# Size of the shared activation slot pool in a full transformer-block kernel with hand-placed scheduling

A Trainium2 kernel in Tile, reviewed for correctness before it was run.

## The reference

~~~python
import jax, jax.numpy as jnp
from jax import lax
import numpy as np
D_MODEL = 2048
BATCH = 1
SEQ = 512
DEPTH = 1
HEAD_DIM = 64
A_HEADS = 8
A_WIDTH = A_HEADS * HEAD_DIM
DILATED_PAIRS = ((128, 1), (512, 4), (2048, 16))
B_WIDTH = 512
CONV_WIDTH = 31
C_Q_HEADS = 16
C_KV_HEADS = 2
C_WIDTH = C_Q_HEADS * HEAD_DIM
C_WINDOW = 128
MIX_WIDTH = A_WIDTH + B_WIDTH + C_WIDTH
IN_WIDTHS = (A_WIDTH, A_WIDTH, A_WIDTH,
             B_WIDTH, B_WIDTH,
             C_WIDTH, C_KV_HEADS * HEAD_DIM, C_KV_HEADS * HEAD_DIM)
IN_WIDTH = sum(IN_WIDTHS)
D_FF = -(-(8 * D_MODEL) // (3 * 256)) * 256
BLOCK = 128
EPS = 1e-6
kernel_name = "hybrid_dilated_conformer_swa_sink_block"
def _rms_norm(x, g):
    xf = x.astype(jnp.float32)
    y = xf * lax.rsqrt(jnp.mean(xf * xf, axis=-1, keepdims=True) + EPS)
    return (y * g.astype(jnp.float32)).astype(x.dtype)
def _layer_norm(x, g, b):
    xf = x.astype(jnp.float32)
    mu = jnp.mean(xf, axis=-1, keepdims=True)
    var = jnp.mean(jnp.square(xf - mu), axis=-1, keepdims=True)
    y = (xf - mu) * lax.rsqrt(var + EPS)
    return (y * g.astype(jnp.float32) + b.astype(jnp.float32)).astype(x.dtype)
def _band_attention(q, k, v, max_dist, sinks=None):
    N, L, Hq, hd = q.shape
    Hk = k.shape[2]
    G = Hq // Hk
    blk = min(BLOCK, L)
    nb = -(-L // blk)
    Lp = nb * blk
    C = blk + max_dist
    qb = jnp.pad(q, ((0, 0), (0, Lp - L), (0, 0), (0, 0))).reshape(N, nb, blk, Hk, G, hd)
    kp = jnp.pad(k, ((0, 0), (max_dist, Lp - L), (0, 0), (0, 0)))
    vp = jnp.pad(v, ((0, 0), (max_dist, Lp - L), (0, 0), (0, 0)))
    idx = jnp.arange(nb)[:, None] * blk + jnp.arange(C)[None, :]
    kb = kp[:, idx]
    vb = vp[:, idx]
    s = jnp.einsum('nbqhgd,nbkhd->nbhgqk', qb, kb,
                   preferred_element_type=jnp.float32) * (hd ** -0.5)
    qpos = jnp.arange(nb)[:, None] * blk + jnp.arange(blk)[None, :]
    kpos = idx - max_dist
    dist = qpos[:, :, None] - kpos[:, None, :]
    valid = (dist >= 0) & (dist <= max_dist) & (kpos[:, None, :] >= 0)
    s = jnp.where(valid[None, :, None, None], s, -jnp.inf)
    m = jnp.max(s, axis=-1)
    if sinks is not None:
        sk = sinks.astype(jnp.float32).reshape(Hk, G)[None, None, :, :, None]
        m = jnp.maximum(m, sk)
    p = jnp.exp(s - m[..., None])
    denom = jnp.sum(p, axis=-1)
    if sinks is not None:
        denom = denom + jnp.exp(sk - m)
    o = jnp.einsum('nbhgqk,nbkhd->nbqhgd', p, vb.astype(jnp.float32))
    denom_t = jnp.transpose(denom, (0, 1, 4, 2, 3))
    o = o / denom_t[..., None]
    lse = jnp.transpose(m, (0, 1, 4, 2, 3)) + jnp.log(denom_t)
    o = o.reshape(N, Lp, Hq, hd)[:, :L]
    lse = lse.reshape(N, Lp, Hq)[:, :L]
    return o, lse
def _dilated_mixture(q, k, v):
    B, S, H, hd = q.shape
    outs, lses = [], []
    for (w, d) in DILATED_PAIRS:
        def to_res(t):
            return t.reshape(B, S // d, d, H, hd).transpose(0, 2, 1, 3, 4).reshape(B * d, S // d, H, hd)
        o, lse = _band_attention(to_res(q), to_res(k), to_res(v), w // d)
        outs.append(o.reshape(B, d, S // d, H, hd).transpose(0, 2, 1, 3, 4).reshape(B, S, H, hd))
        lses.append(lse.reshape(B, d, S // d, H).transpose(0, 2, 1, 3).reshape(B, S, H))
    wts = jax.nn.softmax(jnp.stack(lses, axis=0), axis=0)
    return jnp.einsum('cbsh,cbshd->bshd', wts, jnp.stack(outs, axis=0))
def _conformer_conv(u, gate, conv_w, conv_b, ln_g, ln_b):
    h = u * jax.nn.sigmoid(gate)
    C = h.shape[-1]
    y = lax.conv_general_dilated(h, conv_w[:, None, :].astype(h.dtype), window_strides=(1,),
                                 padding=[(CONV_WIDTH - 1, 0)],
                                 dimension_numbers=('NWC', 'WIO', 'NWC'),
                                 feature_group_count=C)
    y = y + conv_b
    return jax.nn.silu(_layer_norm(y, ln_g, ln_b))
def setup_inputs(seed: int = 0) -> dict:
    key = jax.random.key(seed)
    ks = jax.random.split(key, 17)
    f32 = jnp.float32
    nrm = lambda k, shp: jax.random.normal(k, shp, dtype=f32)
    return {
        "x": nrm(ks[0], (BATCH, SEQ, D_MODEL)),
        "norm1_g": 1.0 + 0.02 * nrm(ks[1], (DEPTH, D_MODEL)),
        "w_in": nrm(ks[2], (DEPTH, D_MODEL, IN_WIDTH)) * D_MODEL ** -0.5,
        "a_q_g": 1.0 + 0.02 * nrm(ks[3], (DEPTH, HEAD_DIM)),
        "a_k_g": 1.0 + 0.02 * nrm(ks[4], (DEPTH, HEAD_DIM)),
        "conv_w": nrm(ks[5], (DEPTH, CONV_WIDTH, B_WIDTH)) * CONV_WIDTH ** -0.5,
        "conv_b": 0.02 * nrm(ks[6], (DEPTH, B_WIDTH)),
        "conv_ln_g": 1.0 + 0.02 * nrm(ks[7], (DEPTH, B_WIDTH)),
        "conv_ln_b": 0.02 * nrm(ks[8], (DEPTH, B_WIDTH)),
        "c_q_g": 1.0 + 0.02 * nrm(ks[9], (DEPTH, HEAD_DIM)),
        "c_k_g": 1.0 + 0.02 * nrm(ks[10], (DEPTH, HEAD_DIM)),
        "c_sinks": 0.5 * nrm(ks[11], (DEPTH, C_Q_HEADS)),
        "w_out": nrm(ks[12], (DEPTH, MIX_WIDTH, D_MODEL)) * MIX_WIDTH ** -0.5,
        "norm2_g": 1.0 + 0.02 * nrm(ks[13], (DEPTH, D_MODEL)),
        "w_gate": nrm(ks[14], (DEPTH, D_MODEL, D_FF)) * D_MODEL ** -0.5,
        "w_up": nrm(ks[15], (DEPTH, D_MODEL, D_FF)) * D_MODEL ** -0.5,
        "w_down": nrm(ks[16], (DEPTH, D_FF, D_MODEL)) * D_FF ** -0.5,
    }
def reference(x, norm1_g, w_in, a_q_g, a_k_g, conv_w, conv_b, conv_ln_g, conv_ln_b,
              c_q_g, c_k_g, c_sinks, w_out, norm2_g, w_gate, w_up, w_down):
    B, S, _ = x.shape
    splits = [int(s) for s in np.cumsum(IN_WIDTHS)[:-1]]
    for l in range(DEPTH):
        h = _rms_norm(x, norm1_g[l])
        proj = h @ w_in[l]
        aq, ak, av, bu, bg, cq, ck, cv = jnp.split(proj, splits, axis=-1)
        aq = _rms_norm(aq.reshape(B, S, A_HEADS, HEAD_DIM), a_q_g[l])
        ak = _rms_norm(ak.reshape(B, S, A_HEADS, HEAD_DIM), a_k_g[l])
        av = av.reshape(B, S, A_HEADS, HEAD_DIM)
        out_a = _dilated_mixture(aq, ak, av).reshape(B, S, A_WIDTH)
        out_b = _conformer_conv(bu, bg, conv_w[l], conv_b[l], conv_ln_g[l], conv_ln_b[l])
        cq = _rms_norm(cq.reshape(B, S, C_Q_HEADS, HEAD_DIM), c_q_g[l])
        ck = _rms_norm(ck.reshape(B, S, C_KV_HEADS, HEAD_DIM), c_k_g[l])
        cv = cv.reshape(B, S, C_KV_HEADS, HEAD_DIM)
        out_c, _ = _band_attention(cq, ck, cv, C_WINDOW - 1, sinks=c_sinks[l])
        out_c = out_c.reshape(B, S, C_WIDTH)
        mix = jnp.concatenate([out_a.astype(x.dtype), out_b.astype(x.dtype),
                               out_c.astype(x.dtype)], axis=-1)
        x = x + mix @ w_out[l]
        h2 = _rms_norm(x, norm2_g[l])
        x = x + (jax.nn.silu(h2 @ w_gate[l]) * (h2 @ w_up[l])) @ w_down[l]
    return x
_drawn_inputs = setup_inputs
def setup_inputs(seed=0):
    import zlib
    import numpy as np
    out = dict(_drawn_inputs(seed))
    spreads = {}
    factors = {'norm1_g': 6.191,
     'a_q_g': 8.0,
     'a_k_g': 8.0,
     'conv_b': 17.287,
     'conv_ln_g': 35.366,
     'conv_ln_b': 36.42,
     'c_q_g': 8.0,
     'c_k_g': 8.0,
     'c_sinks': 200.0,
     'norm2_g': 12.438}
    for name, (base, spread) in spreads.items():
        noise = np.random.default_rng([zlib.crc32(name.encode()), seed]).standard_normal(out[name].shape)
        drawn = base * np.exp(spread * noise) if base else spread * noise
        out[name] = __import__('jax').numpy.asarray(drawn.astype(out[name].dtype))
    for name, factor in factors.items():
        out[name] = (out[name] * factor).astype(out[name].dtype)
    return out
~~~

## The kernel before

This version deadlocked:

~~~text
DeadlockException: Deadlock detected!
Tile w52_2850 (needed by I-2851, InstDMACopy from kernel.py::143) is waiting for a slot of tag 'raw22a' of pool 'weights' (bufs=1); all of that tag's slots are held by w45_2377.
Tile c4pl01_2819 (needed by I-2820, InstTensorTensor from kernel.py::526) is waiting for a slot of tag 's' of pool 'slots' (bufs=66); all of that tag's slots are held by ak00_2758, ak01_2760, ak0h0_2809, ak0h1_2811, ak2h0_2538, ak2h1_2540, ak2l0_2539, ak2l1_2541, av00_2815, av01_2816, bias_a_113, bias_c_114, bu3_2170, c4e10_2701, c4e11_2737, c4ph01_2798, ckh0_870, ckh1_872, ckl0_871, ckl1_873, cv0_686, cv1_687, hh0_126, hh10_351, hh11_370, hh12_395, hh13_414, hh14_439, hh15_458, hh1_134, hh2_155, hh3_182, hh4_209, hh5_230, hh6_257, hh7_278, hh8_305, hh9_326, hl0_127, hl10_352, hl11_371, hl12_3 [cut]
If the tiles on a line above must be live at the same time, raise bufs= for their tag or give some of them another tag.
  line 933, in kernel: with tile.TileContext(nc) as tc:
~~~

~~~python
from collections import defaultdict
from contextlib import ExitStack
import concourse.bass as bass
import concourse.tile as tile
from concourse import mybir
from concourse._compat import with_exitstack
from concourse.masks import make_identity
F32 = mybir.dt.float32
F32R = mybir.dt.float32r
I32 = mybir.dt.int32
AF = mybir.ActivationFunctionType
ALU = mybir.AluOpType
P = 128
T = 512
NT = T // P
D = 2048
KT = D // P
HD = 64
HALF = (slice(0, HD), slice(HD, 2 * HD))
EPS = 1e-6
BIG = -1.0e30
NF = 44
F_CHUNKS = [4, 8, 8, 8, 8, 8]
N_IN = 30
HEAD4 = 4
TAPS = 31
NB = 4
OUT_ORDER = (list(range(16)), [n + o for n in range(8) for o in (0, 8)])
TAP_TICKS = 1.3
SQ, VD, TD, EV = 3, 4, 2, 1
C_TICKS = (1, 6, 2, 2, 2, 2, 5, 1, 3)
A_TICKS = (0, 8, 2, 1, 3, 1, 3, 1, 2)
PROJ = ("bu0 bg0 bu1 bg1 cv ck cq0 bu2 cq3 cq1 cq5 bu3 cq2 bg2 cq7 "
        "bg3 ak2 cq4 ak0 av0 cq6 aq0 ak1 av1 aq1 av2 aq2 ak3 av3 aq3").split()
ROWS = "c0 c1 c2 c4 c5 c3 c7 b2 a0 c6 b1 b0 a1 b3 a2 a3".split()
N_SLOTS = 66
RAW_PLAIN = "22b sb 21 22a 11 sa 12".split()
RAW_DOWN = "21 22a 11 sa 12 22b sb".split()
RAW_BUFS = 7
RAW_EARLY = 5
SPLIT_BUFS = 3
X_AHEAD = 8
SPLIT_AHEAD = 2
ORDER = (5, 1, 7, 6, 2, 4, 3)
TH = T // 2
NJ = KT // 2
C_G1, C_G2, C_CW, C_CB, C_LG, C_LB, C_QK, C_SINK, C_ALL = 0, 16, 32, 156, 160, 164, 168, 172, 188
class Ticks:
    def __init__(self):
        self.now = 0
        self.due = defaultdict(list)
    def after(self, n, fn, *args):
        self.due[self.now + n].append((fn, args))
    def tick(self):
        for fn, args in self.due.pop(self.now, []):
            fn(*args)
        self.now += 1
    def drain(self):
        while self.due:
            self.tick()
class Heads(dict):
    def __init__(self, shared):
        super().__init__()
        self.shared = shared
    def __missing__(self, key):
        return self.shared[key]
@with_exitstack
def kernel_body(ctx: ExitStack, tc: tile.TileContext, xT, wi, wo, wgu, wd, cst_in, outT):
    nc = tc.nc
    cp = ctx.enter_context(tc.tile_pool(name="consts", bufs=1))
    wp = ctx.enter_context(tc.tile_pool(name="weights", bufs=1))
    sp = ctx.enter_context(tc.tile_pool(name="slots", bufs=N_SLOTS))
    ctx.enter_context(tc.manual_schedule())
    psum = {}
    def open_banks(**pools):
        if psum:
            psum.pop("stack").close()
        psum["stack"] = ctx.enter_context(ExitStack())
        for name, bufs in pools.items():
            psum[name] = psum["stack"].enter_context(
                tc.tile_pool(name=f"{name}{len(pools)}", bufs=bufs, space=bass.MemoryType.PSUM))
    open_banks(banks=8)
    ticks = Ticks()
    def slot(name, dt=F32, cols=T):
        return sp.tile([P, cols], dt, name=name, tag="s")
    def bank(name, cols=T):
        return psum["banks"].tile([P, cols], F32, name=name, tag="b")
    units = [wi[0][:, :T], wi[0][:, T:]] + [wi[u] for u in range(1, 2 * N_IN)]
    units += [wo[2 * n + half] for half in range(2) for n in OUT_ORDER[half]]
    f_at = [sum(F_CHUNKS[:c]) for c in range(len(F_CHUNKS))]
    entries, works = [], []
    sums = defaultdict(list)
    raws, held = {}, {}
    def take(buf, key, n=1024):
        assert buf not in held
        held[buf] = key
        raws[key] = (wp.tile([P, 1024], F32, name=f"w{key}", tag=f"raw{buf}", bufs=1), n)
        return raws[key][0]
    def drop(key):
        for buf in [b for b, k in held.items() if k == key]:
            held.pop(buf)
        return raws.pop(key)
    for u, unit in enumerate(units):
        entries.append((RAW_PLAIN[u % RAW_BUFS], u, unit))
        works.append((u, True, nc.vector if u < 2 * N_IN + 1 else nc.gpsimd))
    def group(p, m):
        w = {f"{i + 1}{k + 1}": wgu[4 * (2 * p + i) + 2 * m + k] for i in range(2) for k in range(2)}
        key = {n: (n, p, m) for n in ("11", "12", "21", "22", "s")}
        for n in ("21", "22", "11", "12"):
            entries.append((n + "ab"[m] if n == "22" else n, key[n], w[n]))
        u = len(works)
        def add(to, a, b, last=None):
            def go():
                if to == a:
                    out = raws[key[to]][0]
                else:
                    out = take("s" + "ab"[m], key[to])
                nc.gpsimd.tensor_add(out, raws[key[a]][0], raws[key[b]][0])
                if last:
                    drop(key[last])
            return go
        sums[u - 4].append(add("s", "21", "22"))
        sums[u - 3].append(add("21", "21", "11"))
        sums[u].append(add("s", "s", "11", "11"))
        sums[u + 2].append(add("s", "s", "12"))
        works.extend((key[n], last, None) for n, last in (
            ("s", False), ("11", False), ("21", True), ("s", False), ("12", True), ("22", True), ("s", True)))
    for p in range(NF // 2):
        for m in range(2):
            group(p, m)
    for c, nf in enumerate(F_CHUNKS):
        for n in range(KT):
            o = f_at[c] * P * D + n * P * nf * P
            unit = bass.AP(tensor=wd.tensor, offset=wd.offset + o, ap=[[nf * P, P], [1, nf * P]])
            entries.append((RAW_DOWN[(c * KT + n) % RAW_BUFS], ("d", c, n), unit))
            works.append((("d", c, n), True, nc.gpsimd))
    splits = {}
    at = {"entry": 0, "split": 0, "use": 0}
    def pump(limit):
        while at["entry"] < len(entries) and len(raws) < limit and entries[at["entry"]][0] not in held:
            buf, key, part = entries[at["entry"]]
            n = part.shape[-1]
            nc.sync.dma_start(take(buf, key, n)[:, :n], part)
            at["entry"] += 1
    def split_up_to(i):
        while at["split"] <= min(i, len(works) - 1):
            key, last, eng = works[at["split"]]
            t, n = drop(key) if last else raws[key]
            u = at["split"]
            hi = wp.tile([P, 1024], F32R, name=f"wh{u}", tag="hi", bufs=SPLIT_BUFS)
            lo = wp.tile([P, 1024], F32R, name=f"wl{u}", tag="lo", bufs=SPLIT_BUFS)
            if eng or "high" not in psum:
                eng = eng or nc.vector
                nc.scalar.copy(hi[:, :n], t[:, :n])
                eng.tensor_sub(lo[:, :n], t[:, :n], hi[:, :n].bitcast(F32))
            else:
                near = psum["high"].tile([P, 1024], F32R, name=f"wn{u}", tag="h")
                nc.scalar.copy(near, t)
                nc.scalar.copy(hi, t)
                nc.vector.tensor_sub(lo, t, near.bitcast(F32))
            splits[u] = (hi, lo)
            at["split"] += 1
    def sums_now():
        for fn in sums.pop(at["use"], ()):
            fn()
    def next_unit():
        sums_now()
        u = at["use"]
        at["use"] += 1
        split_up_to(u + SPLIT_AHEAD)
        pump(RAW_EARLY if u < 20 else RAW_BUFS)
        return splits.pop(u)
    def mm3(out, wh, wl, xh, xl, start, stop):
        nc.tensor.matmul(out, wh, xh, start=start, stop=False)
        nc.tensor.matmul(out, wh, xl, start=False, stop=False)
        nc.tensor.matmul(out, wl, xh, start=False, stop=stop)
    cst = cp.tile([P, C_ALL], F32, name="cst")
    nc.scalar.dma_start(cst, cst_in)
    xs = []
    def load_first(k):
        x = slot(f"x{k}")
        nc.sync.dma_start(x, xT[k])
        xs.append(x)
    for k in range(X_AHEAD):
        load_first(k)
        u = k if k < 2 else k // 2 + 1
        if u < RAW_EARLY and (k < 2 or k % 2 == 0):
            pump(u + 1)
    nhalf = cp.tile([P, 8], F32, name="nhalf")
    nc.vector.memset(nhalf, -0.5)
    early = cp.tile([P, 1], F32, name="early")
    nc.scalar.activation(early, nhalf[:, :1], AF.Square)
    ident = cp.tile([P, P], F32, name="ident")
    make_identity(nc, ident)
    ones = cp.tile([P, 1], F32, name="ones")
    nc.vector.memset(ones, 1.0)
    bones = cp.tile([P, 2], F32, name="bones")
    nc.vector.memset(bones, 0.0)
    nc.vector.memset(bones[0:HD, 0:1], 1.0)
    nc.vector.memset(bones[HD:P, 1:2], 1.0)
    def col(i):
        return cst[:, i:i + 1]
    def stat_rows(out, src, rhs):
        for i in range(NT):
            nc.tensor.matmul(out[:, i], src[:, i * P:(i + 1) * P], rhs, start=True, stop=True)
    def spread(src4, name, b=None):
        b = bank(name) if b is None else b
        for i in range(NT):
            nc.tensor.transpose(b[:, i * P:(i + 1) * P], src4[:, i:i + 1].to_broadcast([P, P]), ident)
        return b
    def small(name, cols=NT):
        return cp.tile([P, cols], F32, name=name, tag="small", bufs=24)
    mult_a = slot("mult_a")
    bias_a = slot("bias_a")
    bias_c = slot("bias_c", cols=2 * P)
    gqk = cp.tile([P, 2], F32, name="gqk")
    nsink = cp.tile([P, 16], F32, name="nsink")
    di = slot("di", I32)
    nc.gpsimd.iota(di, pattern=[[-1, T]], base=3 * P, channel_multiplier=1)
    di2 = slot("di2", I32)
    nc.gpsimd.iota(di2[:, :2 * P], pattern=[[-1, 2 * P]], base=P, channel_multiplier=1)
    def masks():
        df, m4, r = slot("df"), slot("m4", I32), slot("r")
        nc.vector.tensor_copy(df, di)
        nc.vector.tensor_single_scalar(m4, di, 3, op=ALU.bitwise_and)
        nc.vector.tensor_scalar(r, m4, 0.0, None, op0=ALU.is_equal)
        nc.vector.scalar_tensor_tensor(mult_a, df, 128.0, r, op0=ALU.is_le, op1=ALU.add)
        nc.vector.tensor_single_scalar(m4, di, 15, op=ALU.bitwise_and)
        nc.vector.tensor_scalar(r, m4, 0.0, None, op0=ALU.is_equal)
        nc.vector.tensor_add(mult_a, mult_a, r)
        nc.vector.scalar_tensor_tensor(mult_a, df, 0.0, mult_a, op0=ALU.is_ge, op1=ALU.mult)
        nc.vector.tensor_scalar(bias_a, mult_a, 0.0, BIG, op0=ALU.is_equal, op1=ALU.mult)
        nc.vector.tensor_copy(df[:, :2 * P], di2[:, :2 * P])
        nc.vector.tensor_scalar(r[:, :2 * P], df[:, :2 * P], 127.0, None, op0=ALU.is_le)
        nc.vector.scalar_tensor_tensor(r[:, :2 * P], df[:, :2 * P], 0.0, r[:, :2 * P], op0=ALU.is_ge, op1=ALU.mult)
        nc.vector.tensor_scalar(bias_c, r[:, :2 * P], 0.0, BIG, op0=ALU.is_equal, op1=ALU.mult)
        for i in range(2):
            nc.vector.scalar_tensor_tensor(gqk[:, i:i + 1], col(C_QK + 2 * i), 8.0, col(C_QK + 2 * i + 1),
                                           op0=ALU.mult, op1=ALU.mult)
        nc.vector.tensor_scalar(nsink, cst[:, C_SINK:C_SINK + 16], -1.0, None, op0=ALU.mult)
    h_hi, h_lo = [], []
    ssum = slot("ssum")
    def scaled(x, g, tag, k):
        hi, lo = slot(f"{tag}h{k}", F32R), slot(f"{tag}l{k}", F32R)
        nc.scalar.activation(hi, x, AF.Copy, scale=g)
        nc.vector.scalar_tensor_tensor(lo, x, g, hi.bitcast(F32), op0=ALU.mult, op1=ALU.subtract)
        return hi, lo
    def add_square(acc, x, k, tag):
        if k == 0:
            nc.scalar.activation(acc, x, AF.Square)
        else:
            sq = slot(f"{tag}{k}")
            nc.scalar.activation(sq, x, AF.Square)
            nc.vector.tensor_add(acc, acc, sq)
    def token_scale(acc, n, name, b=None):
        b = bank(name, NT) if b is None else b
        stat_rows(b[:, :, None], acc, ones)
        v, r = small(name + "v"), small(name + "r")
        nc.vector.tensor_scalar(v, b, 1.0 / n, EPS, op0=ALU.mult, op1=ALU.add)
        nc.gpsimd.tensor_tensor(r, v, nhalf[:, :NT], op=ALU.pow)
        return v, r
    g4 = [bank(f"in{j}") for j in range(HEAD4)]
    h_hl = {}
    for k in range(2):
        h_hl[k] = scaled(xs[k], col(C_G1 + k), "h", k)
        split_up_to(k)
    pump(RAW_EARLY)
    add_square(ssum, xs[0], 0, "sq")
    for k in range(KT):
        if k < 2 or k % 2 == 0:
            wh, wl = next_unit()
            o = 0
        if k + X_AHEAD < KT:
            load_first(k + X_AHEAD)
        if k + 2 < KT:
            h_hl[k + 2] = scaled(xs[k + 2], col(C_G1 + k + 2), "h", k + 2)
        if k + 1 < KT:
            add_square(ssum, xs[k + 1], k + 1, "sq")
        hi, lo = h_hl.pop(k)
        h_hi.append(hi)
        h_lo.append(lo)
        for j in range(HEAD4):
            mm3(g4[j], wh[:, o:o + P], wl[:, o:o + P], hi, lo, k == 0, k == KT - 1)
            o += P
    xs = None
    c64 = cp.tile([P, NT], F32, name="c64")
    r1b = slot("r1b")
    v1, r1 = token_scale(ssum, D, "n1")
    nc.vector.tensor_scalar(c64, v1, HD * EPS, None, op0=ALU.mult)
    masks()
    def project(name):
        b = bank(name)
        for half in range(2):
            wh, wl = next_unit()
            for kk in range(8):
                k = 8 * half + kk
                s = slice(kk * P, (kk + 1) * P)
                mm3(b, wh[:, s], wl[:, s], h_hi[k], h_lo[k], k == 0, k == KT - 1)
                if kk % 2 == 1:
                    ticks.tick()
        return b
    def spread_r1():
        b = spread(r1, "r1s")
        nc.scalar.copy(r1b, b)
    hconv, yconv = {}, {}
    def glu(j, bu, bg):
        t = slot(f"bg{j}")
        nc.vector.tensor_mul(t, bg, r1b)
        nc.scalar.activation(t, t, AF.Sigmoid)
        u = slot(f"bu{j}")
        nc.vector.tensor_mul(u, bu, r1b)
        nc.gpsimd.tensor_mul(u, u, t)
        hconv[j] = u
    def tap(j, i):
        w = TAPS - 1 - i
        c = col(C_CW + j * TAPS + w)
        if i == 0:
            yconv[j] = slot(f"y{j}")
            nc.vector.tensor_scalar(yconv[j], hconv[j], c, col(C_CB + j), op0=ALU.mult, op1=ALU.add)
        else:
            nc.vector.scalar_tensor_tensor(yconv[j][:, i:], hconv[j][:, :T - i], c, yconv[j][:, i:],
                                           op0=ALU.mult, op1=ALU.add)
        if i == TAPS - 1:
            hconv.pop(j)
    ln = {}
    def ln_sum():
        s = slot("lns")
        nc.vector.tensor_add(s, yconv[0], yconv[1])
        nc.vector.tensor_add(s, s, yconv[2])
        nc.vector.tensor_add(s, s, yconv[3])
        ln["s"] = s
    def ln_mean():
        b = bank("lnm", NT)
        stat_rows(b[:, :, None], ln.pop("s"), ones)
        ln["mu"] = small("mu")
        nc.vector.tensor_scalar(ln["mu"], b, 1.0 / 512, None, op0=ALU.mult)
    def ln_center():
        b = spread(ln["mu"], "mus")
        for j in range(NB):
            nc.vector.tensor_sub(yconv[j], yconv[j], b)
    def ln_square():
        ln["s"] = slot("lnv")
        for j in range(NB):
            add_square(ln["s"], yconv[j], j, "lq")
    def ln_var():
        ln["r"] = token_scale(ln.pop("s"), 512, "lv")[1]
    def ln_out(mix):
        b = spread(ln["r"], "lrs")
        for j in range(NB):
            nc.vector.tensor_mul(yconv[j], yconv[j], b)
        for j in range(NB):
            nc.scalar.activation(yconv[j], yconv[j], AF.Silu, bias=col(C_LB + j), scale=col(C_LG + j))
            mix[f"b{j}"] = yconv[j]
    def head_scales(b, name, then):
        raw = slot(name + "raw")
        nc.scalar.copy(raw, b)
        def flip():
            b2 = bank(name + "f")
            for i in range(NT):
                nc.tensor.transpose(b2[:, i * P:(i + 1) * P], raw[:, i * P:(i + 1) * P], ident)
            ticks.after(1, square, b2)
        def square(b2):
            sq = slot(name + "sq")
            nc.scalar.activation(sq, b2, AF.Square)
            ticks.after(1, total, sq)
        def total(sq):
            v = cp.tile([P, NT, 2], F32, name=name + "v", tag="hsv", bufs=3)
            nc.vector.tensor_reduce(v.rearrange("p a b -> p (a b)"), sq.rearrange("p (a b) -> p a b", b=HD),
                                    axis=mybir.AxisListType.X, op=ALU.add)
            nc.vector.tensor_add(v, v, c64[:, :, None].to_broadcast([P, NT, 2]))
            ticks.after(1, power, v)
        def power(v):
            r = cp.tile([P, NT, 2], F32, name=name + "r", tag="hsr", bufs=4)
            nc.gpsimd.tensor_tensor(r, v, nhalf.rearrange("p (a b) -> p a b", b=2), op=ALU.pow)
            then(r)
        ticks.after(SQ, flip)
        return raw
    def do_q(box, b, name):
        def then(r):
            box["rq"] = r
        raw = head_scales(b, name, then)
        box["q at"] = ticks.now + SQ + 4
        q = box["q"] = [slot(f"{name}{h}", F32R) for h in range(2)]
        def high():
            for h in range(2):
                nc.scalar.copy(q[h][HALF[h]], raw[HALF[h]])
            ticks.after(1, low)
        def low():
            for h in range(2):
                nc.vector.tensor_sub(q[h][HALF[1 - h]], raw[HALF[h]], q[h][HALF[h]].bitcast(F32))
        ticks.after(1, high)
    def do_k(box, b, name, gi):
        def then(r):
            ticks.after(2, widen, r)
        raw = head_scales(b, name, then)
        box["k at"] = ticks.now + SQ + TD + 10
        both = []
        def widen(r):
            wide = slot(name + "wide")
            nc.scalar.copy(wide.rearrange("p (a b c) -> p a b c", a=NT, b=2),
                           r[:, :, :, None].to_broadcast([P, NT, 2, HD]))
            ticks.after(1, flip, wide)
        def flip(wide):
            b2 = bank(name + "t")
            for i in range(NT):
                nc.tensor.transpose(b2[:, i * P:(i + 1) * P], wide[:, i * P:(i + 1) * P], ident)
            ticks.after(1, scale, b2)
        def scale(b2):
            for h in range(2):
                both.append(slot(f"{name}{h}"))
                nc.vector.scalar_tensor_tensor(both[h][HALF[h]], raw[HALF[h]], gqk[HALF[h], gi:gi + 1], b2[HALF[h]],
                                               op0=ALU.mult, op1=ALU.mult)
            ticks.after(1, twin)
        def twin():
            for h in range(2):
                nc.sync.dma_start(both[h][HALF[1 - h]], both[h][HALF[h]])
            ticks.after(TD, high)
        def high():
            box["k"] = [(slot(f"{name}h{h}", F32R), slot(f"{name}l{h}", F32R)) for h in range(2)]
            for h in range(2):
                nc.scalar.copy(box["k"][h][0], both[h])
            ticks.after(1, low)
        def low():
            for h, (hi, lo) in enumerate(box["k"]):
                nc.vector.tensor_sub(lo, both[h], hi.bitcast(F32))
    def do_v(box, b, name):
        vs = slot(name + "s")
        nc.vector.tensor_mul(vs, b, r1b)
        def flip():
            b2 = bank(name + "t")
            for i in range(NT):
                nc.tensor.transpose(b2[:, i * P:(i + 1) * P], vs[:, i * P:(i + 1) * P], ident)
            ticks.after(1, high, b2.rearrange("p (a b c) -> p a b c", a=NT, b=2))
        def high(src):
            box["v"] = [slot(f"{name}{h}", F32R).rearrange("p (a b c) -> p a b c", a=NT, b=2) for h in range(2)]
            for h in range(2):
                nc.scalar.copy(box["v"][h][:, :, h], src[:, :, h])
            ticks.after(1, low, src)
        def low(src):
            for h, v in enumerate(box["v"]):
                nc.vector.tensor_sub(v[:, :, 1 - h], src[:, :, h], v[:, :, h].bitcast(F32))
        box["v at"] = ticks.now + VD + 3
        ticks.after(VD, flip)
    UNITS = {
        "c": [[(0, 0, 128, 0), (1, 0, 256, 128)], [(2, 128, 256, 0), (3, 256, 256, 256)]],
        "a": [[(0, 0, 128, 0), (1, 0, 256, 128)], [(2, 0, 384, 0)], [(3, 0, 512, 0)]],
    }
    TBANKS = {
        "c": [[(0, 0, 1), (1, 1, 2)], [(2, 2, 3), (3, 3, 3)]],
        "a": [[(0, 0, 3)], [(1, 1, 3), (3, 3, 3)], [(2, 2, 3)]],
    }
    head_at = [0]
    def attention(kind, box, mix, mi, heads):
        ready, every, step, s1, sx, s2, fl, ev, we = C_TICKS if kind == "c" else A_TICKS
        name = mi
        us = UNITS[kind]
        mask = bias_c if kind == "c" else bias_a
        mw = mask.shape[-1]
        st = {}
        def head(h):
            es = {}
            d = cp.tile([P, 4, NT], F32, name=f"{name}d{h}", tag="soft", bufs=6)
            mx, nm, den, rd = (d[:, i] for i in range(4))
            banks = {}
            def scores(u):
                q = box["q"][h]
                kh, kl = box["k"][h]
                b = banks[u] = bank(f"{name}s{h}{u}")
                for i, k0, n, o in us[u]:
                    qs, ks = slice(i * P, (i + 1) * P), slice(k0, k0 + n)
                    nc.tensor.matmul(b[:, o:o + n], q[:, qs], kh[:, ks], start=True, stop=False)
                    nc.tensor.matmul(b[:, o:o + n], q[:, qs], kl[:, ks], start=False, stop=True)
            def top(u):
                b, rq = banks[u], box["rq"]
                s = slice(us[u][0][0], us[u][-1][0] + 1)
                for i, k0, n, o in reversed(us[u]):
                    nc.vector.tensor_tensor_reduce(b[:, o:o + n], b[:, o:o + n], mask[:, mw - n:],
                                                   op0=ALU.add, op1=ALU.max, scale=1.0, scalar=-3.0e38,
                                                   accum_out=mx[:, i:i + 1])
                nc.vector.scalar_tensor_tensor(nm[:, s], mx[:, s], -1.0, rq[:, s, h], op0=ALU.mult, op1=ALU.mult)
                if kind == "c":
                    nc.vector.tensor_scalar(nm[:, s], nm[:, s], nsink[:, heads[h]:heads[h] + 1], None, op0=ALU.min)
            def exps(u):
                b, rq = banks.pop(u), box["rq"]
                e = es[u] = slot(f"{name}e{h}{u}")
                s = slice(us[u][0][0], us[u][-1][0] + 1)
                for i, k0, n, o in us[u]:
                    acc = dict(accum_out=den[:, i:i + 1]) if kind == "c" else {}
                    nc.scalar.activation(e[:, o:o + n], b[:, o:o + n], AF.Exp, bias=nm[:, i:i + 1],
                                         scale=rq[:, i, h:h + 1], **acc)
                if kind == "c":
                    nc.scalar.activation(mx[:, s], nm[:, s], AF.Exp, bias=col(C_SINK + heads[h]))
            def norm(u):
                e = es[u]
                s = slice(us[u][0][0], us[u][-1][0] + 1)
                if kind == "c":
                    nc.vector.tensor_add(den[:, s], den[:, s], mx[:, s])
                else:
                    for i, k0, n, o in us[u]:
                        nc.vector.scalar_tensor_tensor(e[:, o:o + n], e[:, o:o + n], 1.0, mult_a[:, T - n:],
                                                       op0=ALU.mult, op1=ALU.mult, accum_out=den[:, i:i + 1])
                nc.vector.reciprocal(rd[:, s], den[:, s])
                for i, k0, n, o in us[u]:
                    nc.vector.tensor_scalar(e[:, o:o + n], e[:, o:o + n], rd[:, i:i + 1], None, op0=ALU.mult)
            ph, pl = {}, {}
            def block(i, j):
                for u, un in enumerate(us):
                    for ii, k0, n, o in un:
                        if ii == i:
                            f = o + j * P - k0
                            return es[u][:, f:f + P]
            def flip(t):
                b = bank(f"{name}t{h}{t}")
                o = 0
                for j, i0, i1 in TBANKS[kind][t]:
                    for i in range(i0, i1 + 1):
                        nc.tensor.transpose(b[:, o:o + P], block(i, j), ident)
                        o += P
                ticks.after(ev, high, t, b, o)
            def high(t, b, o):
                ph[t] = slot(f"{name}ph{h}{t}", F32R)
                nc.scalar.copy(ph[t][:, :o], b[:, :o])
                ticks.after(EV, low, t, b, o)
            def low(t, b, o):
                pl[t] = slot(f"{name}pl{h}{t}", F32R)
                nc.vector.tensor_sub(pl[t][:, :o], b[:, :o], ph[t][:, :o].bitcast(F32))
            def weigh():
                b = bank(f"{name}o{h}")
                vals = box["v"][h]
                first = True
                for t, tb in enumerate(TBANKS[kind]):
                    o = 0
                    for j, i0, i1 in tb:
                        n = (i1 + 1 - i0) * P
                        out = b[:, i0 * P:(i1 + 1) * P]
                        v = vals[:, j].rearrange("p a b -> p (a b)")
                        last = t == len(TBANKS[kind]) - 1 and j == tb[-1][0]
                        nc.tensor.matmul(out, v, ph[t][:, o:o + n], start=first, stop=False, skip_group_check=True)
                        nc.tensor.matmul(out, v, pl[t][:, o:o + n], start=False, stop=last, skip_group_check=True)
                        first = False
                        o += n
                ticks.after(1, out_high, b)
            def out_high(b):
                if h == 0:
                    st["mix"] = slot(f"mix_{mi}")
                nc.scalar.copy(st["mix"][HALF[h]], b[HALF[1 - h]])
                ticks.after(EV, out_rows, b)
            def out_rows(b):
                m = st["mix"]
                nc.vector.tensor_add(m[HALF[h]], m[HALF[h]], b[HALF[h]])
                if h == 1:
                    mix[mi] = m
                    if late:
                        ticks.after(1, split_mix, mi)
            at_v = (len(us) - 1) * step + s1 + sx + s2 + fl + len(TBANKS[kind]) - 1 + ev + EV + we
            t0 = max(ticks.now + ready, head_at[0], box["q at"] - s1, box["k at"], box["v at"] - at_v)
            head_at[0] = t0 + every
            t0 -= ticks.now
            for u in range(len(us)):
                tu = t0 + u * step
                ticks.after(tu, scores, u)
                ticks.after(tu + s1, top, u)
                ticks.after(tu + s1 + sx, exps, u)
                ticks.after(tu + s1 + sx + s2, norm, u)
            for t in range(len(TBANKS[kind])):
                ticks.after(t0 + (len(us) - 1) * step + s1 + sx + s2 + fl + t, flip, t)
            ticks.after(t0 + at_v, weigh)
        head(0)
        head(1)
    mix, late = {}, []
    m_hi, m_lo = {}, {}
    def split_mix(name):
        if name not in m_hi:
            m = mix.pop(name)
            hi, lo = slot(f"mh_{name}", F32R), slot(f"ml_{name}", F32R)
            nc.scalar.copy(hi, m)
            nc.vector.tensor_sub(lo, m, hi.bitcast(F32))
            m_hi[name], m_lo[name] = hi, lo
    ticks.after(1, spread_r1)
    ticks.after(2, glu, 0, g4[0], g4[1])
    ticks.after(2, glu, 1, g4[2], g4[3])
    g4 = None
    taps = [(j, i) for j in range(NB) for i in range(TAPS)]
    for n, (j, i) in enumerate(taps):
        ticks.after(3 + int(n * TAP_TICKS), tap, j, i)
    t_ln = 4 + int(len(taps) * TAP_TICKS)
    ticks.after(t_ln, ln_sum)
    ticks.after(t_ln + 2, ln_mean)
    ticks.after(t_ln + 4, ln_center)
    ticks.after(t_ln + 6, ln_square)
    ticks.after(t_ln + 9, ln_var)
    ticks.after(t_ln + 12, ln_out, mix)
    shared = {}
    boxes = {"c": shared}
    part = {}
    for name in PROJ[HEAD4:]:
        kind, what, j = name[0], name[1], name[2:]
        if name == PROJ[-1]:
            for n, row in enumerate(ROWS[:2]):
                ticks.after(4 + n, split_mix, row)
        b = project(name)
        if kind == "b":
            part[what + j] = b
            if what == "g":
                ticks.after(0, glu, int(j), part.pop("u" + j), part.pop("g" + j))
            continue
        if kind == "c":
            box = Heads(shared) if j else shared
        else:
            box = boxes.setdefault(j, {})
        if what == "k":
            do_k(box, b, name, 1 if kind == "c" else 0)
        elif what == "v":
            do_v(box, b, name)
        else:
            do_q(box, b, name)
        if what == "q":
            if kind == "a":
                boxes.pop(j)
            attention(kind, box, mix, kind + j, (int(j), int(j) + 8) if kind == "c" else None)
    b = box = boxes = shared = None
    x2 = {}
    ssum2 = slot("ssum2")
    xr = {}
    def load_x(i):
        if i < KT:
            n = OUT_ORDER[0][i]
            xr[n] = slot(f"xr{n}")
            nc.sync.dma_start(xr[n], xT[n])
    ops = {}
    x2d = {n: tc.dram_tile([P, T], F32, name=f"x2d{n}") for n in range(KT)}
    def halves(t):
        return t[:, :TH], t[:, TH:]
    def operand(q, j, src):
        t = ops[q, j] = slot(f"h{q}_{j}", F32R)
        hi, lo = halves(t)
        nc.scalar.copy(hi, src)
        nc.vector.tensor_sub(lo, src, hi.bitcast(F32))
    def h2_of(j):
        h = []
        for n in (j, j + NJ):
            t = slot(f"h2_{n}")
            nc.scalar.activation(t, x2.pop(n), AF.Copy, scale=col(C_G2 + n))
            h.append(t)
        (h11, h12), (h21, h22) = halves(h[0]), halves(h[1])
        ta, tb = slot(f"ta{j}"), slot(f"tb{j}")
        (n1, n3), (n2, n4) = halves(ta), halves(tb)
        nc.vector.tensor_sub(n1, h11, h12)
        nc.vector.tensor_sub(n3, h12, h22)
        nc.vector.tensor_sub(n2, n3, h11)
        nc.vector.tensor_add(n4, n2, h21)
        for q, src in ((5, n1), (1, h11), (7, n3), (6, n2), (2, h21), (4, n4), (3, h22)):
            operand(q, j, src)
    def residual(n, b, half):
        if half == 0:
            t = x2[n] = xr.pop(n)
            nc.vector.tensor_add(t, t, b)
            return
        t = x2[n]
        nc.vector.tensor_add(t, t, b)
        nc.sync.dma_start(x2d[n], t)
        add_square(ssum2, t, n, "sr")
        if n >= NJ:
            h2_of(n - NJ)
    def split_rows(k):
        for name in ROWS[k:k + 3]:
            if name in mix:
                split_mix(name)
    load_x(0)
    load_x(1)
    late.append(True)
    for half in range(2):
        for i, n in enumerate(OUT_ORDER[half]):
            if half == 1 and i == 2:
                ticks.drain()
                b = None
                open_banks(banks=4, high=2)
            b = bank(f"o{half}_{n}")
            wh, wl = next_unit()
            for kk in range(8):
                k = 8 * half + kk
                row = ROWS[k]
                while row not in m_hi and row not in mix:
                    ticks.tick()
                split_rows(k)
                s = slice(kk * P, (kk + 1) * P)
                mm3(b, wh[:, s], wl[:, s], m_hi[row], m_lo[row], kk == 0, kk == 7)
                if kk % 4 == 3 or i == 0:
                    ticks.tick()
            ticks.after(0, residual, n, b, half)
            if half == 0:
                load_x(i + 2)
        for row in ROWS[8 * half:8 * half + 8]:
            if half == 0:
                m_hi.pop(row), m_lo.pop(row)
    ticks.drain()
    m_hi = m_lo = r1b = mult_a = bias_a = bias_c = None
    r2b = cp.tile([P, 3 * TH], F32, name="r2b")
    R_12, R_21, R_1, R_2 = r2b[:, :T], r2b[:, TH:], r2b[:, :TH], r2b[:, TH:T]
    n2 = {}
    outs = [bank(f"out{i}") for i in range(4)]
    def norm2a():
        n2["r"] = token_scale(ssum2, D, "n2", outs[3][:, :NT])[1]
    def norm2b():
        b = spread(n2["r"], "r2s", outs[3])
        nc.scalar.copy(R_12, b)
        nc.scalar.copy(r2b[:, T:], b[:, :TH])
    ad = {f: tc.dram_tile([P, T], F32, name=f"ad{f}") for f in range(NF)}
    evacs = [[]]
    def evac():
        for fn, *args in evacs.pop(0) if evacs else ():
            fn(*args)
    def later(n, fn, *args):
        while len(evacs) <= n:
            evacs.append([])
        evacs[n].append((fn, *args))
    class Block:
        def __init__(self, p, m, gate):
            self.p, self.gate, self.name = p, gate, f"{'gu'[m]}{p}"
            self.banks = dict(zip((5, 1, 7, 6), outs if m == 0 else (outs[3], outs[1], outs[2], outs[0])))
            self.banks.update({3: self.banks[5], 4: self.banks[7], 2: self.banks[1]})
        def multiply(self, q, w, js):
            wh, wl = w
            b = self.banks[q]
            for j in js:
                x = ops[q, j]
                s = slice(j * P, (j + 1) * P)
                nc.tensor.matmul(b, wh[:, s], x, start=j == 0 and q in (5, 1, 6, 7), stop=False, skip_group_check=True)
                nc.tensor.matmul(b[:, TH:], wl[:, s], x[:, :TH], start=False, stop=j == NJ - 1, skip_group_check=True)
            if js[-1] == NJ - 1:
                later(0, self.done, q)
        def done(self, q):
            main, rest = halves(self.banks[q])
            add, sub = nc.vector.tensor_add, nc.vector.tensor_sub
            def both(out):
                nc.vector.tensor_reduce(out, self.banks[q].rearrange("p (a b) -> p b a", a=2),
                                        axis=mybir.AxisListType.X, op=ALU.add)
            if q == 1:
                self.u = slot(f"{self.name}u")
                self.u1, self.u2 = halves(self.u)
                both(self.u1)
            elif q == 7:
                self.l, self.r = slot(f"{self.name}l"), slot(f"{self.name}r")
                c22 = self.r[:, :TH]
                both(c22)
                for part in halves(self.banks[5]):
                    sub(c22, c22, part)
            elif q == 6:
                add(self.u2, self.u1, main)
                add(self.u2, self.u2, rest)
                c22 = self.r[:, :TH]
                nc.gpsimd.tensor_sub(c22, c22, self.u2)
            elif q == 2:
                both(self.r[:, TH:])
                nc.gpsimd.tensor_mul(self.r, self.r, self.gate.r if self.gate else R_21)
                if not self.gate:
                    self.finish(self.r)
            elif q == 4:
                c21 = self.l[:, TH:]
                sub(c21, main, self.u2)
                add(c21, c21, rest)
            elif q == 3:
                c12 = self.l[:, :TH]
                add(c12, main, self.u2)
                add(c12, c12, rest)
                self.u = self.u1 = self.u2 = None
                nc.gpsimd.tensor_mul(self.l, self.l, self.gate.l if self.gate else R_21)
                if not self.gate:
                    self.finish(self.l)
                else:
                    later(0, self.keep)
        def finish(self, t):
            later(0, nc.scalar.activation, t, t, AF.Silu)
            later(1, nc.gpsimd.tensor_mul, t, t, R_21)
        def keep(self):
            f = 2 * self.p
            (c12, c21), (c22, c11) = halves(self.l), halves(self.r)
            for (a, b), (one, two) in (((f, 0), (c11, c12)), ((f + 1, 0), (c21, c22))):
                nc.sync.dma_start(ad[a][:, :TH], one)
                nc.sync.dma_start(ad[a][:, TH:], two)
            self.l = self.r = self.gate = None
    raw_a, act = {}, {}
    def load_a(f):
        if f < NF:
            raw_a[f] = slot(f"a{f}")
            nc.sync.dma_start(raw_a[f], ad[f])
    def split_a(f):
        if f < NF:
            t = raw_a.pop(f)
            act[f] = (slot(f"ah{f}", F32R), slot(f"al{f}", F32R))
            nc.scalar.copy(act[f][0], t)
            nc.vector.tensor_sub(act[f][1], t, act[f][0].bitcast(F32))
    EARLY = 6
    for p in range(NF // 2):
        gate = None
        for m in range(2):
            blk = Block(p, m, gate)
            early_w = []
            for i, q in enumerate(ORDER):
                sums_now()
                evac()
                w = next_unit()
                if p == m == 0 and i < 2:
                    blk.multiply(q, w, range(EARLY))
                    early_w.append((q, w))
                    if i == 1:
                        for q, w in early_w:
                            blk.multiply(q, w, range(EARLY, NJ))
                else:
                    blk.multiply(q, w, range(NJ))
                if p == m == 0 and i == 2:
                    norm2b()
                if p == m == 0 and i == 1:
                    norm2a()
                if p == NF // 2 - 1 and m == 1:
                    for k in [k for k in ops if k[0] == q]:
                        ops.pop(k)
                    if i >= 2:
                        if i > 2:
                            for f in (2 * i - 6, 2 * i - 5):
                                split_a(f)
                        for f in (2 * i - 4, 2 * i - 3):
                            load_a(f)
            gate = blk
    blk = gate = None
    while evacs:
        evac()
    outs = None
    y = {}
    last_c = len(F_CHUNKS) - 1
    def load_x2(n):
        if n < KT:
            y[n] = slot(f"y{n}")
            nc.sync.dma_start(y[n], x2d[n])
    def add(c, n, b, cols=slice(0, T)):
        nc.vector.tensor_add(y[n][:, cols], y[n][:, cols], b[:, cols])
        if c == last_c:
            (nc.scalar if n == KT - 1 and cols.start == 0 else nc.sync).dma_start(outT[n][:, cols], y[n][:, cols])
    for c in range(len(F_CHUNKS)):
        fs = list(range(f_at[c], f_at[c] + F_CHUNKS[c]))
        for f in fs:
            if f not in act:
                if f not in raw_a:
                    load_a(f)
                split_a(f)
        following = list(range(fs[-1] + 1, fs[-1] + 1 + (F_CHUNKS[c + 1] if c < last_c else 0)))
        for n in range(KT):
            evac()
            if c == 0:
                load_x2(n)
            wh, wl = next_unit()
            for cols in ([slice(0, TH), slice(TH, T)] if c == last_c and n == KT - 1 else [slice(0, T)]):
                b = bank(f"d{c}_{n}_{cols.start}")
                for kk, f in enumerate(fs):
                    s = slice(kk * P, (kk + 1) * P)
                    hi, lo = act[f]
                    mm3(b[:, cols], wh[:, s], wl[:, s], hi[:, cols], lo[:, cols], kk == 0, kk == len(fs) - 1)
                if c == last_c and n == KT - 1:
                    add(c, n, b, cols)
                else:
                    later(0, add, c, n, b)
            if n % 2 == 1 and n // 2 < len(following):
                load_a(following[n // 2])
            if n % 2 == 1 and 0 < n // 2 <= len(following):
                split_a(following[n // 2 - 1])
        for f in fs:
            act.pop(f)
    while evacs:
        evac()
    ticks.drain()
def _layout(i):
    import numpy as np
    f = {k: np.asarray(v) for k, v in i.items()}
    x = f["x"][0]
    xT = np.ascontiguousarray(x.T).reshape(KT, P, T)
    w = f["w_in"][0].reshape(KT, P, -1)
    at = {"a": {"q": 0, "k": 512, "v": 1024}, "b": {"u": 1536, "g": 2048}, "c": {"k": 3584, "v": 3712}}
    tiles = []
    for name in PROJ:
        kind, what, j = name[0], name[1], int(name[2:] or 0)
        if kind + what == "cq":
            o = 2560 + HD * j
            tiles.append([*range(o, o + HD), *range(o + 8 * HD, o + 9 * HD)])
        else:
            o = at[kind][what] + P * j
            tiles.append(range(o, o + P))
    cols = np.concatenate([np.asarray(list(t)) for t in tiles])
    w = w[:, :, cols].reshape(KT, P, N_IN, P)
    head = w[:, :, :HEAD4].reshape(8, 2, P, HEAD4, P).transpose(0, 2, 1, 3, 4).reshape(8, P, 1024)
    rest = w[:, :, HEAD4:].reshape(2, 8, P, N_IN - HEAD4, P).transpose(3, 0, 2, 1, 4).reshape(-1, P, 1024)
    wi = np.concatenate([head, rest])
    rows = []
    for name in ROWS:
        kind, j = name[0], int(name[1:])
        if kind == "c":
            o = 1024 + HD * j
            rows += [*range(o, o + HD), *range(o + 8 * HD, o + 9 * HD)]
        else:
            o = (512 if kind == "b" else 0) + P * j
            rows += range(o, o + P)
    wo = f["w_out"][0][np.asarray(rows)].reshape(2, 8, P, KT, P)
    wo = np.ascontiguousarray(wo.transpose(3, 0, 2, 1, 4)).reshape(2 * KT, P, 1024)
    gu = [f[n][0].reshape(2, 8, P, NF, P).transpose(3, 0, 2, 1, 4) for n in ("w_gate", "w_up")]
    wgu = np.ascontiguousarray(np.stack(gu, axis=1)).reshape(4 * NF, P, 1024)
    wd, at = [], 0
    for n in F_CHUNKS:
        part = f["w_down"][0][at * P:(at + n) * P].reshape(n, P, KT, P)
        wd.append(part.transpose(2, 1, 0, 3).reshape(-1))
        at += n
    wd = np.concatenate(wd).reshape(NF * P, D)
    def per_channel(v, n):
        return v.reshape(n, P).T
    def per_dim(v):
        return np.tile(v, 2)[:, None]
    cst = np.concatenate([
        per_channel(f["norm1_g"][0], KT), per_channel(f["norm2_g"][0], KT),
        f["conv_w"][0].T.reshape(NB, P, TAPS).transpose(1, 0, 2).reshape(P, NB * TAPS),
        per_channel(f["conv_b"][0], NB), per_channel(f["conv_ln_g"][0], NB), per_channel(f["conv_ln_b"][0], NB),
        per_dim(f["a_q_g"][0]), per_dim(f["a_k_g"][0]), per_dim(f["c_q_g"][0]), per_dim(f["c_k_g"][0]),
        np.broadcast_to(f["c_sinks"][0], (P, 16)),
    ], axis=1)
    assert cst.shape == (P, C_ALL)
    return {"xT": xT, "wi": wi, "wo": wo, "wgu": wgu, "wd": wd, "cst": np.ascontiguousarray(cst)}
def kernel(**inputs):
    import numpy as np
    import concourse.bacc as bacc
    from concourse.bass_utils import run_bass_kernel_spmd
    arrays = {f"in_{n}": np.ascontiguousarray(a) for n, a in _layout(inputs).items()}
    nc = bacc.Bacc("TRN2", target_bir_lowering=False, num_devices=1)
    args = [nc.dram_tensor(n, a.shape, mybir.dt.from_np(a.dtype), kind="ExternalInput").ap()
            for n, a in arrays.items()]
    out = nc.dram_tensor("out_T", (KT, P, T), F32, kind="ExternalOutput").ap()
    with tile.TileContext(nc) as tc:
        kernel_body(tc, *args, out)
    r = run_bass_kernel_spmd(nc, [arrays], core_ids=[0])
    got = r.results[0]["out_T"].reshape(D, T)
    return np.ascontiguousarray(got.T).reshape(1, T, D)
~~~

## The change

The kernel computes one block (dilated attention, a conformer convolution, sliding-window attention with sinks, output projection and gated MLP) with fp32 operands split into high and low F32R parts. All activations share one tag of 2 KiB tiles, and a tick table fixes the issue order. The previous build ran out of these tiles while attention heads overlapped the remaining projections. This version raises the pool from 66 to 75 tiles, using SBUF that was idle, so that the overlapped schedule fits.

~~~diff
--- before.py
+++ after.py
@@ -32,9 +32,9 @@
 A_TICKS = (0, 8, 2, 1, 3, 1, 3, 1, 2)
 PROJ = ("bu0 bg0 bu1 bg1 cv ck cq0 bu2 cq3 cq1 cq5 bu3 cq2 bg2 cq7 "
         "bg3 ak2 cq4 ak0 av0 cq6 aq0 ak1 av1 aq1 av2 aq2 ak3 av3 aq3").split()
 ROWS = "c0 c1 c2 c4 c5 c3 c7 b2 a0 c6 b1 b0 a1 b3 a2 a3".split()
-N_SLOTS = 66
+N_SLOTS = 75
 RAW_PLAIN = "22b sb 21 22a 11 sa 12".split()
 RAW_DOWN = "21 22a 11 sa 12 22b sb".split()
 RAW_BUFS = 7
 RAW_EARLY = 5
~~~

## The check

The check is the build for the chip, then a run in the instruction-level simulator with its race detector on. The run must end, and the outputs must be finite and agree with the reference within bounds. The ways it can end:

A. it passes
B. a data race: two accesses to the same memory (SBUF, PSUM or DRAM) that nothing orders, a PSUM bank conflict among them
C. a semaphore race: a wait that different increments can meet, or an increment or clear that is not ordered with a wait and can change what the wait sees
D. deadlock or hang: instructions wait on each other for ever, whether the build finds the cycle, the simulator stops, or the run times out
E. NaN or inf turns up in an output or on the way
F. wrong values: finite, but they differ from the reference by more than the check allows
G. a read of memory that was never written or still holds another tile's data, or an access out of bounds
H. the build refuses the kernel: no space, an operand or instruction that the hardware rules do not allow, or a check of the builder such as low-precision accumulation
I. the chip stops the program with an error

## The review, before the run

Only `N_SLOTS` changes. Three questions decide the result: does the larger pool fit, does 75 cover every later peak, and does a second shortage wait behind the first.

**SBUF space, the least trusted place.**
- `slots`: 75 × 2048 = 153,600 B per partition.
- `weights`: seven `raw` tags × 4096 = 28,672 B, plus `hi` and `lo` at 3 × 4096 each = 24,576 B. Together 53,248 B.
- `consts`, padded to 32 B: `cst` 768, `ident` 512, `small` 768, `soft` 384, `r2b` 3072, the rest 480. Together 5,984 B.
- The total is 212,832 B. The Trainium skill's SBUF page gives about 208 KiB usable, which is 212,992 B. Hardly anything remains, so 75 is exactly the largest count that fits. Much more would not fit.

**What the old deadlock shows.** `di` is absent from the holders although a closure still names it, so a tile is freed at its last access. `c4ph01` is held but `c4ph00` is not, so PE had run ahead into `weigh` and each engine follows its own order. The `raw22a` wait is secondary: the split that frees `w45` sits behind the blocked vector instruction. A count of live tiles in program order is therefore a safe upper bound.

**Slot peaks in the projection phase.** Each `project` takes 8 ticks.
- The old failure is at tick 133: c4 head 0 has t0 = 117 and `low(1)` comes at +16. My program-order count before that write is 68, or 66 after PE's early releases, which matches the message.
- Tick 134, with `ak0l*` and all four c4 `ph`/`pl`: 70.
- Ticks 139–140, with cq6 `raw`/`sq`: about 71.
- Tick 165, with `ak1h`, `av1`, `lns` and a new `e`: at most 72.
- Tick 171 is the highest. It holds 32 h tiles, 3 of masks and `r1b`, 8 c mixes, 4 y, ak2 4, ak1 4, av1 2, av0 2, aq1 3, a0 head 0 `ph`/`pl` 6 and a0 head 1 `e` 3, which is 71. `lnv` and one `lq` bring it to 73.
- After tick 179 the count stays below 70, and the h tiles drain during aq3.

**Slot peaks later.**
- Half 1 of the output projection, `h2_of(6)`: 42 operands, 16 mix halves, 2 remaining x2, `ssum2` and 4 temporaries make 65. The seven new operands, against staggered releases, peak at 69.
- Gate/up: 56 operands plus at most about 7 block tiles.
- Down: 16 y, at most 32 act tiles and a few raw tiles, about 51.

Every peak is within 75.

**PSUM banks.** Score, flip, weigh, project and head-scale banks reach about 7 of 8, at ticks 161 and 166–167. After `open_banks(banks=4, high=2)`, the four `outs` fill one pool and the two 4 KiB `high` tiles the other four banks. The `ticks.drain()` before it retires old users.

**Weight buffers.** `take` asserts that a buffer is free, and tracing already completed. With `EARLY`, unit u is still needed when u+3 is split into 3 `hi` buffers. PE can still finish `range(EARLY, NJ)` because all `ops` were emitted earlier, so the buffer is released and no cycle forms.

**Values.** The seven-product scheme checks out. With the first weight row negated, C11 = Q1+Q2, C22 = Q7−Q5−(Q1+Q6), C21 = Q7+Q4−(Q1+Q6) and C12 = Q5+Q3+(Q1+Q6), as `done` computes. The in-place raw sums run after the splits that need the old value and before those that need the new one. `R_21` matches the (second, first) token-half order of `l` and `r`.

**PSUM accumulation.** `weigh` starts only its first matmul, and later columns overwrite where the written-bit is clear. Mid-group reads of banks 1, 5 and 7 are ordered by Tile.

**Races and uninitialised reads.** Tile generates the waits. Both halves of each `both` tile are written before `high`, through the twin DMA. The `x2d` and `ad` DRAM tiles are written well before they are read.

Chances: A 0.72, B 0.02, C 0.01, D 0.09, E 0.01, F 0.04, G 0.02, H 0.08, I 0.01.

Forecast: A.

## The result

The version passed the check.

## Why

The diff changes one line, and the two runs differ only by it. With `N_SLOTS = 66` the build reported a deadlock; with `N_SLOTS = 75` the check passed. So the slot shortage was the only blocking fault in the old version. No second deadlock lay behind it.

**The old wait, in code order.**
- Each `project` takes eight ticks. `cq4` is the fourteenth projection after `HEAD4`, so it ends at tick 112.
- `box["q at"]` is then 119, and head 0 gets t0 = 117. Its `low(1)`, which writes `c4pl01`, falls at tick 133.
- All 66 holders were first written before that.
- The `weigh` of this head comes later, at tick 136. Its `pl[t]` matmul needs `c4pl01`, so PE stops there and keeps `c4ph01`.
- The flips that would release `c4e10` and `c4e11` are queued on PE behind that matmul.
- `ak00` and `ak01` are released by the `ak0` `low` at tick 134, behind the blocked subtraction on VectorE.
- `w45` is last read by its split, emitted when unit 43 is fetched at tick 136, also after the blocked subtraction. `w52` comes after that. The `raw22a` line in the message is therefore a consequence.

**Why more slots are enough.** Tiles of tag `s` get their slots in the order of first writes. If the live count in code order never exceeds the slots, the earliest unfinished instruction can always obtain its tile of that tag. The point above needs at least 67. The hand count in the review peaks at 73 near tick 171, where `ln_square` adds `lnv` and `lq`. The pass agrees with a sufficient pool but does not confirm 73.

**Why it fits.** The pool takes 75 × 2048 = 153,600 bytes per partition, the weights 53,248 and the constants about 5,984. The sum is 212,832 of about 212,992 bytes. By this sum a 76th slot would be refused for space (not run).

**A place where code order alone does not protect.** The first gate/up unit is number 93: 61 input units plus 32 output units come before it.
- When unit 94 is fetched, `split_up_to(u + SPLIT_AHEAD)` splits unit 96. With `SPLIT_BUFS = 3`, its `hi` tile needs the buffer of unit 93.
- The last reads of unit 93 come later in the code, in `blk.multiply(q, w, range(EARLY, NJ))`.
- This does not lock, because every `ops` tile was emitted before the block loop and the splits of 93 and 94 precede that of 96. PE reaches those reads without waiting for the blocked copy.
- Had one of those operands been emitted on ScalarE after the split of 96, a cycle would have closed (not run).

**PSUM reuse in gate/up.** Products 3, 4 and 2 accumulate into the banks of 5, 7 and 1; `start` is set only for `q in (5, 1, 6, 7)`. The reads in `done` for 1 and 7 are emitted before the matmuls that add 2, 4 and 3, so Tile makes those matmuls wait. Emitting the `q == 7` reads after product 4 would have put Q4 into `c22`, giving wrong values (not run).

**Not settled.** The smallest working count between 67 and 75, the true peak, the spare PSUM banks and the numerical margin are not shown.

## On a chip

The Trainium skill's page on ScalarE activation LUTs reports `exp` measured off by up to 165 ULP on trn2, for inputs in [1,2). This kernel leans on Exp, Sigmoid and Silu, and nothing shown says how closely the simulator follows those tables, so the numerical margin on a chip stays open. Execution time on a chip is likewise not shown.

## The review in hindsight

The forecast was right. Two steps decided it. The byte sum showed that 75 slots fit with hardly anything left. The live count was then carried past the point of the old deadlock, through the projection, output, gate/up and down phases, instead of stopping at the tile named in the message. Matching the count of 66 against the old message tested the method on a known run.

Reading the `raw22a` line as secondary was also right: the split that frees `w45` follows the blocked subtraction on VectorE.

One real weakness remains. The counts at ticks 133 to 165 are given as totals without the full list of tiles, so a reader cannot check them from the review alone, and the pass shows only that 75 was enough. The sentence "A count of live tiles in program order is therefore a safe upper bound" also rests on slots being handed out in the order of first writes, which it leaves unsaid. For `hi` at `EARLY` the code-order count is four against three buffers; the review rightly treated that place separately.

## What to carry to other kernels

When a deadlock is answered by raising `bufs`, add up the whole SBUF budget in bytes, then count live tiles in code order through every later phase, because the message shows the waits at the point where the build stopped, not a shortage that comes later. Place each reported wait in code order to tell the first cause from its consequences. Where a tag's code-order count exceeds its buffers, check that the engine holding the old tile can reach its last read without anything queued behind the waiting write.
